# A change to a kernel

A Trainium2 kernel in raw Bass. Each change is traced through the code before it is run; then its result is given, and at the end why.

## The inputs

From the reference program:

~~~python
D_MODEL = 1024
BATCH = 1
SEQ = 256
DEPTH = 2
GRID_W = 64
HEAD_DIM = 64
EPS = 1e-6
ROPE_THETA = 10000.0
Q_BLOCK = 128
NEG_INF = -1e30
NA_HEADS = 4
NA_WIN_ROWS = 8
NA_WIN_COLS = 16
GQA_Q_HEADS = 6
GQA_KV_HEADS = 2
DIL_GROUPS = ((128, 1), (512, 4), (2048, 16))
DIL_HEADS_PER_GROUP = 2
DIL_HEADS = len(DIL_GROUPS) * DIL_HEADS_PER_GROUP
QA_W = NA_HEADS * HEAD_DIM
QB_W = GQA_Q_HEADS * HEAD_DIM
QC_W = DIL_HEADS * HEAD_DIM
KA_W = NA_HEADS * HEAD_DIM
KB_W = GQA_KV_HEADS * HEAD_DIM
KC_W = DIL_HEADS * HEAD_DIM
Q_W = QA_W + QB_W + QC_W
KV_W = KA_W + KB_W + KC_W
N_BRANCHES = 3
GATE_W = N_BRANCHES * D_MODEL
IN_W = Q_W + 2 * KV_W + GATE_W
BR_A = NA_HEADS * HEAD_DIM
BR_B = GQA_Q_HEADS * HEAD_DIM
BR_C = DIL_HEADS_PER_GROUP * HEAD_DIM
BRANCH_W = BR_A + BR_B + BR_C
FFN_DIM = 2816
N_EXPERTS = 8
TOP_K = 2
EXPERT_DIM = 3584
kernel_name = 'hybrid_gated_mixer_encoder'
_drawn_inputs = setup_inputs
def setup_inputs(seed: int = 0) -> dict:
    key = jax.random.key(seed)
    ks = jax.random.split(key, 12)
    n_dense = (DEPTH + 1) // 2
    n_moe = DEPTH // 2
    f32 = jnp.float32
    nrm = jax.random.normal
    x = nrm(ks[0], (BATCH, SEQ, D_MODEL), f32)
    norm_gains = 1.0 + 0.1 * nrm(ks[1], (DEPTH, 2, D_MODEL), f32)
    w_in = nrm(ks[2], (DEPTH, D_MODEL, IN_W), f32) * D_MODEL ** -0.5
    qk_gains = 1.0 + 0.1 * nrm(ks[3], (DEPTH, 3, 2, HEAD_DIM), f32)
    na_rpb = 0.1 * nrm(ks[4], (DEPTH, NA_HEADS, 2 * NA_WIN_ROWS - 1, 2 * NA_WIN_COLS - 1), f32)
    branch_scale = jnp.concatenate([
        jnp.full((BR_A,), BR_A ** -0.5, f32),
        jnp.full((BR_B,), BR_B ** -0.5, f32),
        jnp.full((BR_C,), BR_C ** -0.5, f32)])
    w_branch = nrm(ks[5], (DEPTH, BRANCH_W, D_MODEL), f32) * branch_scale[None, :, None]
    w_out = nrm(ks[6], (DEPTH, D_MODEL, D_MODEL), f32) * D_MODEL ** -0.5
    ffn_w_gu = nrm(ks[7], (n_dense, D_MODEL, 2 * FFN_DIM), f32) * D_MODEL ** -0.5
    ffn_w_down = nrm(ks[8], (n_dense, FFN_DIM, D_MODEL), f32) * FFN_DIM ** -0.5
    moe_router = nrm(ks[9], (n_moe, D_MODEL, N_EXPERTS), f32) * D_MODEL ** -0.5
    moe_w_gu = nrm(ks[10], (n_moe, N_EXPERTS, D_MODEL, 2 * EXPERT_DIM), f32) * D_MODEL ** -0.5
    moe_w_down = nrm(ks[11], (n_moe, N_EXPERTS, EXPERT_DIM, D_MODEL), f32) * EXPERT_DIM ** -0.5
    return {'x': x, 'norm_gains': norm_gains, 'w_in': w_in, 'qk_gains': qk_gains,
            'na_rpb': na_rpb, 'w_branch': w_branch, 'w_out': w_out,
            'ffn_w_gu': ffn_w_gu, 'ffn_w_down': ffn_w_down, 'moe_router': moe_router,
            'moe_w_gu': moe_w_gu, 'moe_w_down': moe_w_down}
def setup_inputs(seed=0):
    import zlib
    import numpy as np
    out = dict(_drawn_inputs(seed))
    spreads = {}
    factors = {}
    for name, (base, spread) in spreads.items():
        noise = np.random.default_rng([zlib.crc32(name.encode()), seed]).standard_normal(out[name].shape)
        drawn = base * np.exp(spread * noise) if base else spread * noise
        out[name] = __import__('jax').numpy.asarray(drawn.astype(out[name].dtype))
    for name, factor in factors.items():
        out[name] = (out[name] * factor).astype(out[name].dtype)
    return out
~~~

## The kernel

This version passes the check below. Parts that the changes do not touch are left out, as marked.

~~~python
from contextlib import ExitStack
import numpy as np
import concourse.bass as bass
from concourse import mybir
F32 = mybir.dt.float32
F32R = mybir.dt.float32r
I32 = mybir.dt.int32
ALU = mybir.AluOpType
ACT = mybir.ActivationFunctionType
AX_X = mybir.AxisListType.X
P = 128
SEQ, D_MODEL, DEPTH = 256, 1024, 2
BLOCKS = SEQ // P
DC = D_MODEL // P
HEAD = 64
# ... lines 16 to 18 left out
SCALE = HEAD ** -0.5
# ... lines 20 to 27 left out
Q_HEADS = NA_HEADS + GQA_Q + DIL_HEADS
# ... lines 29 to 40 left out
TILE = 2048
# ... lines 42 to 51 left out
DENSE_RING = 6
MOE_RING = 14
HI_RING = 3
SCATTER_BANKS = (2, 3, 6, 7)
C_IDENT = 0
# ... lines 57 to 95 left out
    for layer in range(DEPTH):
        tiles += [("qkv", layer, n) for n in range(QKV_TILES)]
# ... lines 98 to 117 left out
DENSE = dense_tiles()
MOE = moe_tiles()
ND = len(DENSE)
PLACE = {t: n for n, t in enumerate(DENSE)}
WIDTH = [OC * 256 if kind == "branch" else TILE for kind, _, _ in DENSE] + [TILE] * len(MOE)
MOE_PLACE = {t: j for j, t in enumerate(MOE)}
def build(nc, x_in, norm_gains, w_in, qk_gains, na_rpb, w_branch, w_out, ffn_w_gu, ffn_w_down,
# ... lines 125 to 135 left out
    with ExitStack() as ctx:
        def sb(name, cols, dt=F32, scope=ctx):
            return scope.enter_context(nc.sbuf_tensor(name, [P, cols], dt))
        def sb_split(name, cols):
            with ExitStack() as scope:
                raw = sb(name, cols, F32, scope)
            return raw, sb(name + "_lo", cols, F32R)
        def sem(name):
            return ctx.enter_context(nc.semaphore(name))
        bank = [ctx.enter_context(nc.psum_tensor(f"bank{i}", [P, 512], F32)) for i in range(8)]
# ... lines 146 to 153 left out
        gain_rows = sb("gain_rows", P)
        gainT = sb("gainT", 2 * DEPTH * DC)
# ... lines 156 to 159 left out
        rstd = sb("rstd", BLOCKS)
# ... lines 161 to 182 left out
        raw_slot = [raw[:, :] for raw, _ in slots]
        lo_slot = [lo[:, :] for _, lo in slots]
        hi_slot = [w_hi[:, s * TILE:(s + 1) * TILE] for s in range(HI_RING)]
# ... lines 186 to 192 left out
        hT = [pair(a_hi, a_lo, DC * SEQ, SEQ), pair(b_hi, b_lo, DC * SEQ, SEQ)]
# ... lines 194 to 209 left out
        gains = gainT[:, :].rearrange("p (k c) -> p k c", c=DC)
# ... lines 211 to 216 left out
        ident = cst[:, C_IDENT:C_IDENT + P]
# ... lines 218 to 243 left out
        x_loaded, ident_loaded, gains_loaded, cst_loaded = [sem(f"x_block{b}_loaded") for b in range(BLOCKS)], sem("ident_loaded"), sem("gains_loaded"), sem("cst_loaded")
        router_loaded, router_hi_ready, router_ready = sem("router_loaded"), sem("router_hi_ready"), sem("router_ready")
        logitsT_done, logitsT_ready = sem("logitsT_done"), sem("logitsT_ready")
        qk_gain_loaded, bias_loaded = sem("qk_gain_loaded"), sem("bias_loaded")
        slot_landed = [sem(f"slot{i}_landed") for i in range(MOE_RING)]
        hi_ready = sem("hi_ready")
        lo_ready = sem("lo_ready")
        w_used = sem("w_used")
        gainT_done, gainT_ready = sem("gainT_done"), sem("gainT_ready")
# ... lines 253 to 258 stand in the diff
        qk_ready = sem("qk_ready")
        qkT_done = sem("qkT_done")
        qkT_ready = [sem("qkT_even_ready"), sem("qkT_odd_ready")]
        gate_copied = sem("gate_copied")
        score_done, score_masked = sem("score_done"), sem("score_masked")
        max_ready, exp_done = sem("max_ready"), sem("exp_done")
        probT_done, probT_ready = sem("probT_done"), sem("probT_ready")
        prob_ready, pv_done, oT_hi_ready, oT_ready = sem("prob_ready"), sem("pv_done"), sem("oT_hi_ready"), sem("oT_ready")
        sigmoid_done, y_done, y_read = sem("sigmoid_done"), sem("y_done"), sem("y_read")
        merged_sum, merged_hi_ready, merged_ready = sem("merged_sum"), sem("merged_hi_ready"), sem("merged_ready")
        residual_done, x_ready = sem("residual_done"), sem("x_ready")
        ffn_silu_done, ffn_act_ready = sem("ffn_silu_done"), sem("ffn_act_ready")
        logits_done, gap_ready, gap_exp, sel_ready, rank_done, most_ready = (
            sem("logits_done"), sem("gap_ready"), sem("gap_exp"), sem("sel_ready"), sem("rank_done"), sem("most_ready"))
        choose_ready, weigh_ready, picked_done, picked_ready = (
            sem("weigh_ready"), sem("choose_ready"), sem("picked_done"), sem("picked_ready"))
        picked_hi, act_hi = sem("picked_hi"), sem("act_hi")
        gain_row_loaded, h_scaled = sem("gain_row_loaded"), sem("h_scaled")
        banks_read = sem("banks_read")
        placeT_done, placeT_ready = sem("placeT_done"), sem("placeT_ready")
        silu_done, act_ready, actT_done, actT_ready = sem("silu_done"), sem("act_ready"), sem("actT_done"), sem("actT_ready")
        y_hi_ready, y_ready, scattered = sem("y_hi_ready"), sem("y_ready"), sem("scattered")
        dve_step = sem("dve_step")
        pool_step = sem("pool_step")
        expert_rank = sem("expert_rank")
# ... lines 284 to 289 stand in the diff
            return item * MOE_TILES + (ND + j + 1)
        def ffn_bank(s, g):
            return bank[g] if s == 0 else bank[4 + 2 * (s % 2) + g]
        def o_place(u):
            col = UNITS[u][2]
            return slice(col % P, col % P + HEAD), col // P
        def moe_slot(j):
            return slot_order[j % MOE_RING]
        def split_hi(act, n, landed, raw, free):
            act.wait_ge(*landed)
            if free is not None:
                act.wait_ge(w_used, free)
            nc.scalar.copy(hi_slot[n % HI_RING][:, 0:WIDTH[n]], raw[:, 0:WIDTH[n]]).then_inc(hi_ready, 1)
        def split_lo(eng, n, slot, hi_count, begun=False):
            eng.wait_ge(hi_ready, hi_count)
            cols = slice(WIDTH[n] // 2 if begun else 0, WIDTH[n])
            raw, hi, lo = [v[:, cols] for v in (raw_slot[slot], hi_slot[n % HI_RING], lo_slot[slot])]
            eng.tensor_tensor(lo, raw, hi, ALU.subtract).then_inc(lo_ready, 1)
        class Splitter:
            def __init__(self, eng, part):
                self.eng, self.part, self.next, self.next_moe, self.begun = eng, part, 0, 0, False
            def dense(self, upto):
                for n in range(self.next, min(upto, ND)):
                    slot = n % DENSE_RING
                    if self.part == "hi":
                        split_hi(self.eng, n, (slot_landed[slot], 16 * (n // DENSE_RING + 1)), raw_slot[slot],
                                 n - HI_RING + 1 if n >= HI_RING else None)
                    else:
                        split_lo(self.eng, n, slot, n + 1, self.begun)
                    self.next, self.begun = n + 1, False
            def dense_half(self, upto):
                self.dense(upto - 1)
                n = self.next
                if n < upto and not self.begun:
                    self.eng.wait_ge(hi_ready, n + 1)
                    cols = slice(0, WIDTH[n] // 2)
# ... lines 326 to 356 left out
        def _(sp):
            def source(kind, layer, n):
                def rows(w):
                    return w.rearrange("(c p) n -> p c n", p=P)
                if kind == "qkv":
                    col = n // 2 * COLS
                    return rows(w_in[layer])[:, n % 2 * 4:n % 2 * 4 + 4, col:col + COLS]
                if kind == "gate":
                    return rows(w_in[layer])[:, :, QKV_W + n * 256:QKV_W + (n + 1) * 256]
                if kind == "branch":
                    return rows(w_branch[layer])[:, :, n * 256:(n + 1) * 256]
                if kind == "out":
                    return rows(w_out[layer])[:, 2 * n:2 * n + 2, :]
                if kind == "d":
# ... lines 371 to 383 stand in the diff
                    sp.dma_start(attn_cst[:, :], constants[:, C_BAND:]).then_inc(cst_loaded, 16)
                    sp.dma_start(cst[:, C_TRI:], constants[:, C_TRI:C_BAND]).then_inc(cst_loaded, 16)
                    sp.dma_start(router, moe_router[0].rearrange("(c p) e -> p c e", p=P)).then_inc(router_loaded, 16)
                src = source(*tile)
                dst = raw_slot[n % DENSE_RING][:, 0:int(np.prod(src.shape[1:]))]
                if n >= DENSE_RING:
                    sp.wait_ge(w_used, n - DENSE_RING + 1)
                sp.dma_start(dst.rearrange("p (c n) -> p c n", c=src.shape[1]), src)\
                    .then_inc(slot_landed[n % DENSE_RING], 16)
            def load_tile(j, e):
                kind, f, half = MOE[j]
                if kind == "d":
                    w = moe_w_down[0, e].rearrange("(c p) n -> p c n", p=P)
                    src = w[:, f * JB + 2 * half:f * JB + 2 * half + 2, :]
                else:
                    col = f * COLS + (EXPERT_DIM if kind == "u" else 0)
                    w = moe_w_gu[0, e].rearrange("(c p) n -> p c n", p=P)
                    src = w[:, 4 * half:4 * half + 4, col:col + COLS]
                slot = moe_slot(j)
                sp.dma_start(raw_slot[slot].rearrange("p (c n) -> p c n", c=src.shape[1]), src)\
                    .then_inc(slot_landed[slot], 16)
            def load_first(before, e):
                for j in range(MOE_RING):
                    sp.wait_ge(w_used, moe_used(before, MOE_TILES - MOE_RING + j))
                    load_tile(j, e)
            def load_rest(item, e):
                for j in range(MOE_RING, MOE_TILES):
                    sp.wait_ge(w_used, moe_used(item, j - MOE_RING))
                    load_tile(j, e)
            def load_round(first_item):
                with sp.Fori(0, EXPERTS - 1) as e:
# ... lines 415 to 417 left out
            for j in range(MOE_RING):
                slot = slot_order[j]
                if slot < DENSE_RING:
                    sp.wait_ge(w_used, ND - DENSE_RING + dense_order.index(slot) + 1)
                elif slot < DENSE_RING + attn_slots:
                    sp.wait_ge(oT_ready, DEPTH * NU)
                else:
                    sp.wait_ge(merged_ready, DEPTH * DC)
                load_tile(j, 0)
            load_round(0)
            if OVER:
                sp.wait_ge(most_ready, 1)
# ... lines 430 to 434 left out
            sp.wait_ge(x_final, 1)
            sp.dma_start(out.rearrange("(b p) n -> p b n", p=P), x).then_inc(stored, 16)
            sp.wait_ge(stored, 16)
        @block.gpsimd
        def _(pool):
# ... lines 440 to 458 left out
            def norm_power(k):
                for b in range(BLOCKS):
# ... lines 461 to 463 left out
                    nc.gpsimd.tensor_tensor(rstd[:, b:b + 1], first, neg_half[:, 0:1], ALU.pow).then_inc(rstd_ready, 1)
            def head_power(layer, lo, hi, pieces):
# ... lines 466 to 468 left out
                half = neg_half[:, 0:BLOCKS * (hi - lo)].rearrange("p (b h) -> p b h", b=BLOCKS)
                nc.gpsimd.tensor_tensor(hr[:, :, lo:hi], v, half, ALU.pow).then_inc(head_rstd_ready, 1)
            def rope_tables(layer):
# ... lines 472 to 477 left out
                for br in range(2):
                    groups = 2 if br == 0 else 1
                    w = HEAD // groups // 2
                    for qk in range(2):
                        kind = 2 * br + qk
                        g = qkg[:, br + 1, qk, :]
                        nc.gpsimd.tensor_tensor(tab[:, kind, 0], rope_cs[:, br, 0],
                                                g.unsqueeze(1).broadcast_to([P, BLOCKS, HEAD]), ALU.mult)
                        for half in range(2):
                            for gr in range(groups):
                                a = gr * 2 * w + half * w
                                c = gr * 2 * w + (1 - half) * w
                                last = nc.gpsimd.tensor_tensor(
                                    tab[:, kind, 1, :, a:a + w], rope_cs[:, br, 1, :, a:a + w],
                                    g[:, c:c + w].unsqueeze(1).broadcast_to([P, BLOCKS, w]), ALU.mult)
                last.then_inc(tab_ready, 1)
            def bias_mask(layer):
                pool.wait_ge(bias_loaded, 16 * BLOCKS * 2 * NA_HEADS * (layer + 1))
                v = bias_sb[:, :].rearrange("p (n c) -> p n c", c=GRID_W)
                nc.gpsimd.tensor_tensor(v, v, colmask.unsqueeze(1).broadcast_to([P, v.shape[1], GRID_W]),
                                        ALU.add).then_inc(bias_ready, 1)
            for layer in range(DEPTH):
# ... lines 500 to 505 stand in the diff
                head_power(layer, Q_HEADS, QK_HEADS, 8)
                bias_mask(layer)
                if layer + 1 < DEPTH:
                    pool.wait_ge(score_masked, len(MASKED_TILES) * (layer + 1))
                    load_bias(layer + 1)
                norm_power(2 * layer + 1)
            pool.wait_ge(gain_row_loaded, 16)
            pool.wait_ge(xT_done, 4 * 2 * DEPTH)
            for b in range(BLOCKS):
                nc.gpsimd.tensor_tensor(h[:, b, :], h[:, b, :], gain_row, ALU.mult).then_inc(h_scaled, 1)
        @block.scalar
        def _(act):
            gains_by_layer = qk_gains.rearrange("l a b d -> l (a b d)")
            split = Splitter(act, "hi")
            def norm_squares(k):
                for b in range(BLOCKS):
                    if k == 0:
                        act.wait_ge(x_loaded[b], 16)
                    for half in range(2):
                        if k:
                            act.wait_ge(x_ready, 4 * (k - 1) + 2 * b + half + 1)
                            act.wait_ge(rstd_ready, BLOCKS * k)
# ... lines 528 to 541 stand in the diff
                for i in range(QKV_TILES):
                    n, b = i // 2, i % 2
                    last_tile = used(layer, "qkv", 2 * n + 1)
                    split.dense(last_tile + 2)
                    if b == 0:
# ... lines 547 to 556 left out
                    if 0 < width < COLS:
                        nc.scalar.copy(qk_sb[:, b, n * COLS:QK_W], bank[i % 4][:, 0:width])
                        nc.scalar.copy(v_sb[:, b, 0:COLS - width], bank[i % 4][:, width:]).then_inc(qkv_copied, 1)
                    elif width:
                        nc.scalar.copy(qk_sb[:, b, n * COLS:(n + 1) * COLS], bank[i % 4][:, :]).then_inc(qkv_copied, 1)
                    else:
                        nc.scalar.copy(v_sb[:, b, n * COLS - QK_W:(n + 1) * COLS - QK_W],
                                       bank[i % 4][:, :]).then_inc(qkv_copied, 1)
            def gate_out(layer, p):
                last_tile = used(layer, "gate", p)
                split.dense(last_tile + 1)
                act.wait_ge(w_used, last_tile)
                nc.scalar.copy(gatesT[:, 2 * p:2 * p + 2, :].rearrange("p i t -> p (i t)"),
                               bank[4 + p % 2][:, :]).then_inc(gate_copied, 1)
            def exponents(layer, u):
# ... lines 572 to 574 left out
                for b in range(BLOCKS):
                    if kind == "B":
                        s = next(i for i, t in enumerate(SCORE_TILES) if t == (u, 0))
                        src, scale = bank[s % 3][:, b * SEQ:(b + 1) * SEQ], SCALE
                    else:
                        src, scale = score_area[:, b * n:(b + 1) * n], 1.0
                    last = nc.scalar.activation(prob_area[:, b * n:(b + 1) * n], src, ACT.Exp,
                                                bias=nmax[:, u, b:b + 1], scale=scale,
                                                accum_out=esum[:, u, b:b + 1])
                last.then_inc(exp_done, 1)
            def probT_out(layer, u):
                for g in range(len(UNITS[u][0])):
                    s = SCORE_TILES.index((u, g))
# ... lines 588 to 590 left out
                    nc.scalar.copy(probT[:, 2 * g:2 * g + 2, :].rearrange("p c t -> p (c t)"),
                                   bank[6 + s % 2][:, :]).then_inc(probT_ready, 1)
            def oT_hi_part(layer, u):
                rows, chunk = o_place(u)
                act.wait_ge(pv_done, NU * layer + u + 1)
                nc.scalar.copy(oT[0][rows, chunk, :], bank[3][rows, 0:SEQ]).then_inc(oT_hi_ready, 1)
            def sigmoid(layer, m):
                v = gatesT[:, m:3 * DC:DC, :]
                nc.scalar.activation(v, v, ACT.Sigmoid).then_inc(sigmoid_done, 1)
            def merged_hi_part(layer, m):
                act.wait_ge(merged_sum, DC * layer + m + 1)
# ... lines 602 to 609 stand in the diff
                    act.wait_ge(qk_ready, 4 * (layer + 1))
                    act.dma_start(qk_gain[:, :], gains_by_layer[layer + 1].partition_broadcast(P))\
                        .then_inc(qk_gain_loaded, 16)
                for p in range(EARLY_PAIRS):
                    gate_out(layer, p)
                for g in range(1, QKT_PAIRS, 2):
                    act.wait_ge(qkT_done, QKT_PAIRS * layer + g + 1)
                    nc.scalar.copy(qkT[:, 2 * g:2 * g + 2, :].rearrange("p c t -> p (c t)"),
                                   bank[QKT_BANKS[g % 4]][:, :]).then_inc(qkT_ready[1], 1)
                for u in range(NU + 1):
                    if u:
                        probT_out(layer, u - 1)
                    split.dense(used(layer, "gate", GATE_AT[u][-1] // 2) + 1)
# ... lines 623 to 633 left out
                split.dense(used(layer, "branch", 1))
                sigmoid(layer, 1)
                for m in range(2, DC):
                    if m % 2 == 0:
                        split.dense(used(layer, "branch", m // 2 - 1) + (3 if m == 4 else 2))
# ... lines 639 to 644 left out
                if layer == DEPTH - 1:
                    act.wait_ge(merged_ready, DEPTH * DC)
# ... lines 647 to 670 left out
            def expert(item, e, more):
                def act_hi_part(f):
# ... lines 673 to 675 left out
                    nc.scalar.copy(actT[0][:, f % 2].rearrange("p j t -> p (j t)"), bank[6][:, :]).then_inc(act_hi, 1)
# ... lines 677 to 692 left out
                for g in range(2):
                    nc.scalar.activation(y_hi[:, g * 512:(g + 1) * 512], bank[g][:, :], ACT.Copy,
                                         scale=slot_weight).then_inc(y_hi_ready, 1)
# ... lines 696 to 698 left out
            passes(act, first_picks, expert)
        @block.vector
        def _(dve):
            steps = [0]
            def own(ins):
# ... lines 704 to 723 stand in the diff
                    last.then_inc(hT_ready, 1)
            def head_sums(layer, i):
                n, b = i // 2, i % 2
                heads = min(8, QK_HEADS - 8 * n)
                dve.wait_ge(square_done, 8 * layer + i + 1)
# ... lines 729 to 731 left out
            def rotate(src, dst, kind, groups, b):
# ... lines 733 to 736 left out
                nc.vector.tensor_tensor(ra, src, tab[:, kind, 0, b].unsqueeze(1).broadcast_to([P, heads, HEAD]), ALU.mult)
                for gr in range(groups):
                    for half in range(2):
                        a = gr * 2 * w + half * w
                        c = gr * 2 * w + (1 - half) * w
                        last = nc.vector.tensor_tensor(
                            rb[:, :, a:a + w], src[:, :, c:c + w],
                            tab[:, kind, 1, b, a:a + w].unsqueeze(1).broadcast_to([P, heads, w]), ALU.mult)
# ... lines 745 to 751 left out
            def qk_norm_rope(layer, qk, splits_to):
# ... lines 753 to 756 left out
                lo = 0 if qk == 0 else Q_HEADS
# ... lines 758 to 769 left out
            def masked_scores(layer, u):
                tiles, _, _, kind = UNITS[u]
                n = len(tiles) * SEQ
                if kind != "B":
# ... lines 774 to 795 left out
                    dve.wait_ge(score_masked, len(MASKED_TILES) * layer + MASKED_TILES.index(s) + 1)
                    nc.vector.tensor_reduce(nmax[:, u, :], score_area[:, 0:BLOCKS * n].rearrange("p (b k) -> p b k", b=BLOCKS),
                                            AX_X, ALU.max, negate=True).then_inc(max_ready, 1)
                else:
# ... lines 800 to 803 left out
                    nc.vector.tensor_scalar(nmax[:, u, :], nmax[:, u, :], SCALE, None, ALU.mult).then_inc(max_ready, 1)
# ... lines 805 to 812 left out
            def oT_lo_part(layer, u):
                rows, chunk = o_place(u)
                dve.wait_ge(oT_hi_ready, NU * layer + u + 1)
                nc.vector.tensor_tensor(oT[1][rows, chunk, :], bank[3][rows, 0:SEQ], oT[0][rows, chunk, :],
                                        ALU.subtract).then_inc(oT_ready, 1)
            def merge(layer, m):
# ... lines 819 to 827 left out
                nc.vector.tensor_tensor(gate_y[s], ab[:, :].rearrange("p (b t) -> p b t", b=2),
                                        gatesT[:, m:2 * DC:DC, :], ALU.mult)
                nc.vector.tensor_tensor(gate_yc[s], c[:, 0:SEQ], gatesT[:, 2 * DC + m, :], ALU.mult).then_inc(y_read, 1)
# ... lines 831 to 833 left out
            def merged_lo_part(layer, m):
                dve.wait_ge(merged_hi_ready, DC * layer + m + 1)
                nc.vector.tensor_tensor(mergedT[1][:, m, :], gate_sum[m % 2], mergedT[0][:, m, :], ALU.subtract)\
                    .then_inc(merged_ready, 1)
            def split_router():
# ... lines 839 to 841 left out
                nc.vector.tensor_tensor(router_lo[:, :], router_sb[:, :], router_hi[:, :], ALU.subtract).then_inc(router_ready, 1)
# ... lines 843 to 845 left out
                        dve.wait_ge(residual_done, 3 * k + i + 1)
                    else:
                        dve.wait_ge(w_used, last_tile)
                    v = x[:, i // 2, (i % 2) * 512:(i % 2 + 1) * 512]
                    nc.vector.tensor_tensor(v, v, bank[i][:, :], ALU.add).then_inc(x_ready, 1)
# ... lines 851 to 857 stand in the diff
                    if i == 5:
                        qk_norm_rope(layer, 0, used(layer, "qkv", 7) + 1)
                split.dense(used(layer, "qkv", QKV_TILES - 1) + 2)
                qk_norm_rope(layer, 1, used(layer, "gate", 0) + 1)
                split.dense(used(layer, "gate", EARLY_PAIRS - 1))
# ... lines 863 to 866 left out
                split.dense(used(layer, "gate", EARLY_PAIRS - 1) + 1)
                for u in range(NU + 1):
                    if u < NU:
                        masked_scores(layer, u)
                        if len(GATE_AT[u]) > 1:
                            split.dense(used(layer, "gate", GATE_AT[u][-1] // 2) + 1)
# ... lines 873 to 876 left out
                    else:
                        split.dense(tile_after)
                    if u:
                        oT_lo_part(layer, u - 1)
                for m in range(0, DC, 2):
                    last = m == DC - 2
                    split.dense(used(layer, "branch", m // 2) + (2 if last else 1))
                    merge(layer, m)
                    merge(layer, m + 1)
                    if not last:
                        split.dense(used(layer, "branch", m // 2) + 2)
# ... lines 888 to 893 left out
                if layer % 2 == 0:
                    for s in range(FFN_STEPS):
# ... lines 896 to 904 left out
                        hi, lo = [v[:, s % 2].rearrange("p j t -> p (j t)") for v in ffn_actT]
                        own(nc.vector.tensor_copy(hi, ffn_act[s % 2]))
                        nc.vector.tensor_tensor(lo, ffn_act[s % 2], hi, ALU.subtract).then_inc(ffn_act_ready, 1)
# ... lines 908 to 928 left out
            nc.vector.tensor_tensor(gap, v1, v0, ALU.subtract).then_inc(gap_ready, 1)
# ... lines 930 to 949 left out
            def weigh_tokens(item, e):
                dve.wait_ge(choose_ready, item + 1)
                nc.vector.tensor_tensor(weigh, choose, over_slots(gate_x[:, e, :]), ALU.mult).then_inc(weigh_ready, 1)
            def picked_lo_part(item, g):
                hi, lo = [v[:, 4 * g:4 * g + 4, :].rearrange("p c t -> p (c t)") for v in pickedT]
                dve.wait_ge(picked_hi, item * 2 + (g + 1))
                nc.vector.tensor_tensor(lo, bank[4 + g][:, :], hi, ALU.subtract).then_inc(picked_ready, 1)
# ... lines 957 to 964 left out
            def expert(item, e, more):
                def act_product(f):
# ... lines 967 to 970 left out
                    nc.vector.tensor_tensor(moe_act[f % 2], moe_act[f % 2], bank[3][:, :], ALU.mult).then_inc(act_ready, 1)
                def act_split(f):
                    if f < FBLOCKS - 1:
                        split.moe(item, MOE_PLACE[("g", f + 1, 1)] + 1 + 2)
                    hi, lo = [v[:, f % 2].rearrange("p j t -> p (j t)") for v in actT]
                    dve.wait_ge(act_hi, item * FBLOCKS + f + 1)
                    nc.vector.tensor_tensor(lo, bank[6][:, :], hi, ALU.subtract).then_inc(actT_ready, 1)
# ... lines 978 to 1000 left out
                for g in range(2):
                    col = slice(g * 512, (g + 1) * 512)
                    dve.wait_ge(y_hi_ready, item * 2 + (g + 1))
                    nc.vector.scalar_tensor_tensor(out=y_lo[:, col], in0=bank[g][:, :], scalar=slot_weight,
                                                   in1=y_hi[:, col], op0=ALU.mult, op1=ALU.subtract).then_inc(y_ready, 1)
# ... lines 1006 to 1018 left out
        def _(pe):
            def parts(n, slot, c, width):
                return [v[:, 0:width].rearrange("p (c n) -> p c n", c=c) for v in (hi_slot[n % HI_RING], lo_slot[slot])]
            def dense_tile(kind, layer, i, chunks):
                n = PLACE[(kind, layer, i)]
                pe.wait_ge(lo_ready, n + 1)
                return parts(n, n % DENSE_RING, chunks, WIDTH[n])
            def moe_tile(item, kind, f, half, chunks):
                j = MOE_PLACE[(kind, f, half)]
                n = ND + j
                pe.wait_ge(lo_ready, item * MOE_TILES + (n + 1))
                return parts(n, moe_slot(j), chunks, TILE)
            def product(place, lhs, rhs, first, last):
# ... lines 1032 to 1043 stand in the diff
                            pe.wait_ge(h_ready, 2 * BLOCKS * k + 2 * b + c // 4 + 1)
                        last = nc.tensor.transpose(bank[4 + c % 4][:, (c // 4) * SEQ + b * P:(c // 4) * SEQ + (b + 1) * P],
                                                   h[:, b, c * P:(c + 1) * P], ident)
                        if b == BLOCKS - 1 and c >= 4:
                            last.then_inc(xT_done, 1)
# ... lines 1049 to 1052 left out
            def scores(layer, u):
                for g, (qc, kc, half) in enumerate(UNITS[u][0]):
                    s = SCORE_TILES.index((u, g))
                    if s >= 3:
# ... lines 1057 to 1059 left out
                        else:
                            pe.wait_ge(score_masked, len(MASKED_TILES) * layer + MASKED_TILES.index(s - 3) + 1)
                    rows = slice(half * HEAD, (half + 1) * HEAD)
                    for b in range(BLOCKS):
                        last = nc.tensor.matmul(bank[s % 3][:, b * SEQ:(b + 1) * SEQ], qkT[rows, qc, b * P:(b + 1) * P],
                                                qkT[rows, kc, :], start=True, stop=True)
                    last.then_inc(score_done, 1)
            def prob_transposes(layer, u):
# ... lines 1068 to 1070 left out
                for g in range(len(tiles)):
                    s = SCORE_TILES.index((u, g))
                    if s >= 2:
                        pe.wait_ge(probT_ready, NS * layer + s - 1)
                    for kc in range(2):
                        for b in range(BLOCKS):
                            col = b * n + g * SEQ + kc * P
                            last = nc.tensor.transpose(bank[6 + s % 2][:, kc * SEQ + b * P:kc * SEQ + (b + 1) * P],
                                                       prob_area[:, col:col + P], ident)
                    last.then_inc(probT_done, 1)
            def values(layer, u):
                vcols = UNITS[u][1]
                pe.wait_ge(probT_ready, NS * layer + SCORE_TILES.index((u, len(vcols) - 1)) + 1)
                if NU * layer + u:
                    pe.wait_ge(oT_ready, NU * layer + u)
                rows, _ = o_place(u)
                project(bank[3][rows, 0:SEQ],
                        lambda c: v_sb[:, c % 2, vcols[c // 2]:vcols[c // 2] + HEAD],
                        lambda c: probT[:, c, :], 2 * len(vcols)).then_inc(pv_done, 1)
            def attention(layer):
# ... lines 1091 to 1097 stand in the diff
                                pe.wait_ge(qkv_copied, QKV_TILES * layer + i - 3)
# ... lines 1099 to 1106 stand in the diff
                                last.then_inc(qkv_done, 1)
                        last.then_inc(w_used, 1)
                gate_w = [None]
                def gates(i):
                    p, j = i // 2, i % 2
                    if j == 0:
                        gate_w[0] = dense_tile("gate", layer, p, DC)
# ... lines 1114 to 1125 left out
                for g in range(QKT_PAIRS):
# ... lines 1127 to 1131 left out
                    for c in range(2):
                        for b in range(BLOCKS):
                            last = nc.tensor.transpose(bank[QKT_BANKS[g % 4]][:, c * SEQ + b * P:c * SEQ + (b + 1) * P],
                                                       qk_sb[:, b, (2 * g + c) * P:(2 * g + c + 1) * P], ident)
# ... lines 1136 to 1151 left out
                def branch(n):
                    w = dense_tile("branch", layer, n, OC)
                    for j in range(2):
# ... lines 1155 to 1158 left out
                        for i in (0, 2, 1):
                            place, (lo, hi) = places[i], chunks[i]
                            for c in range(lo, hi):
                                if m == 0 and c == o_place(NU - 1)[1]:
                                    pe.wait_ge(oT_ready, NU * (layer + 1))
                                last = product(place, (w[0][:, c, j * P:(j + 1) * P], w[1][:, c, j * P:(j + 1) * P]),
                                               (oT[0][:, c, :], oT[1][:, c, :]), c == lo, c == hi - 1)
                        last.then_inc(w_used if j else y_done, 1)
                def project_out(n):
                    w = dense_tile("out", layer, n, 2)
# ... lines 1169 to 1175 left out
            def rows_product(actT, w, chunks, first, last):
                for i in range(4):
                    tok, col = slice(i // 2 * P, (i // 2 + 1) * P), slice(i % 2 * 512, (i % 2 + 1) * 512)
# ... lines 1179 to 1184 left out
            def dense_ffn(layer):
                def gate_up(s):
                    for g, kind in enumerate("gu"):
                        w = dense_tile(kind, layer, s, DC)
                        if s >= 2 and g == 0:
                            pe.wait_ge(ffn_act_ready, s - 1)
# ... lines 1191 to 1197 stand in the diff
                        last.then_inc(w_used, 1)
                def down(s):
                    w = dense_tile("d", layer, s, 2)
                    pe.wait_ge(ffn_act_ready, s + 1)
                    act = [v.rearrange("p s j t -> p (s j) t") for v in ffn_actT]
                    rows_product(act, w, (2 * (s % 2), 2 * (s % 2) + 1), s == 0, s == FFN_STEPS - 1)
                for s in range(FFN_STEPS):
                    gate_up(s)
                    if s:
# ... lines 1207 to 1220 stand in the diff
            pe.wait_ge(logitsT_ready, 1)
            for b in range(BLOCKS):
                last = nc.tensor.transpose(bank[0][:, SEQ + b * EXPERTS:SEQ + (b + 1) * EXPERTS],
                                           logitsT[:, b * P:(b + 1) * P], ident[0:EXPERTS, 0:EXPERTS])
# ... lines 1225 to 1244 left out
            def expert(item, e, more):
                def up(kind, f):
                    for half in range(2):
                        w = moe_tile(item, kind, f, half, 4)
                        if f == 0 and kind == "g":
                            pe.wait_ge(picked_ready, item * 2 + half + 1)
                        if f == 0 and half == 0:
                            pe.wait_ge(banks_read, item * 4 + 1 + "gu".index(kind))
# ... lines 1253 to 1257 left out
                        for c in range(4):
                            rows = 4 * half + c
# ... lines 1260 to 1336 left out
        for r, parts in enumerate(([row, row, col, col], [line, line])):
# ... lines 1338 to 1363 left out
~~~

## The check

Each version is built for the chip and then run in the instruction-level simulator with its race detector on. The run must end, and the outputs must be finite and agree with the reference within bounds. A version can fail by a data race, a semaphore race, a deadlock, NaN or inf, wrong values, a read of memory that it has not written, or a refusal by the build. The simulator fills memory that was never written with NaN and refuses most reads of bytes that still belong to an earlier tile.

## Change 1, to the kernel above

~~~diff
--- before.py
+++ after.py
@@ -253,6 +253,8 @@
         sumsq_done, rstd_ready = sem("sumsq_done"), sem("rstd_ready")
         h_ready, xT_done = sem("h_ready"), sem("xT_done")
         hT_hi_ready, hT_ready = sem("hT_hi_ready"), sem("hT_ready")
+        half_tile_landed, half_hi_ready, half_lo_ready = sem("half_tile_landed"), sem("half_hi_ready"), sem("half_lo_ready")
+        first_hT_hi, first_hT = sem("first_hT_hi"), sem("first_hT")
         qkv_done, square_done, ss_done, qkv_copied = sem("qkv_done"), sem("square_done"), sem("ss_done"), sem("qkv_copied")
         head_rstd_ready = sem("head_rstd_ready")
         tab_ready, bias_ready = sem("tab_ready"), sem("bias_ready")
@@ -284,6 +286,12 @@
         x_final, stored = sem("x_final"), sem("stored")
         block = ctx.enter_context(nc.Block())
         OVER = ROUNDS > 1
+        HALF_TILE = [slice(i * TILE // 2, (i + 1) * TILE // 2) for i in range(2)]
+        FIRST_ORDER = [(b, c) for half in range(2) for b in range(BLOCKS) for c in range(4 * half, 4 * half + 4)]
+        def first_bank(b, c):
+            return bank[4 + 2 * b + c % 2][:, c // 2 * P:(c // 2 + 1) * P]
+        def later_norm(k):
+            return DC * (k - 1)
         def used(layer, kind, i):
             return PLACE[(kind, layer, i)] + 1
         def moe_used(item, j):
@@ -371,13 +379,22 @@
                     return rows(ffn_w_down[layer])[:, 2 * n:2 * n + 2, :]
                 col = n * FFN_COLS + (FFN if kind == "u" else 0)
                 return rows(ffn_w_gu[layer])[:, :, col:col + FFN_COLS]
-            for b in range(BLOCKS):
+            def load_block(b):
                 sp.dma_start(x[:, b, :], x_in[b * P:(b + 1) * P, :]).then_inc(x_loaded[b], 16)
+            def load_half(i, landed):
+                sp.dma_start(raw_slot[0][:, HALF_TILE[i]].rearrange("p (c n) -> p c n", c=2),
+                             source(*DENSE[0])[:, 2 * i:2 * i + 2, :]).then_inc(landed, 16)
+            load_block(0)
             sp.dma_start(cst[:, C_IDENT:C_TRI], constants[:, C_IDENT:C_TRI]).then_inc(ident_loaded, 16)
+            load_half(0, half_tile_landed)
+            load_block(1)
             sp.dma_start(gain_rows[0:2 * DEPTH * DC, :], norm_gains.rearrange("l k (c p) -> (l k c) p", p=P))\
                 .then_inc(gains_loaded, 16)
+            load_half(1, slot_landed[0])
             for n, tile in enumerate(DENSE):
-                if n == 2:
+                if n == 0:
+                    continue
+                if n == DENSE_RING:
                     gains_by_layer = qk_gains.rearrange("l a b d -> l (a b d)")
                     sp.dma_start(qk_gain[:, :], gains_by_layer[0].partition_broadcast(P))\
                         .then_inc(qk_gain_loaded, 16)
@@ -500,6 +517,7 @@
                 first = PLACE[("qkv", layer, 0)]
                 norm_power(2 * layer)
                 if layer == 0:
+                    pool.wait_ge(slot_landed[DENSE_RING - 1], 16)
                     load_bias(0)
                 rope_tables(layer)
                 head_power(layer, 0, Q_HEADS, 4)
@@ -528,14 +546,28 @@
                         cols = slice(half * 512, (half + 1) * 512)
                         nc.scalar.activation(h[:, b, cols], x[:, b, cols], ACT.Square, scale=D_MODEL ** -0.5,
                                              accum_out=sumsq[:, 2 * b + half:2 * b + half + 1]).then_inc(sumsq_done, 1)
+                    if k == 0:
+                        act.wait_ge(*((slot_landed[0], 16) if b else (half_tile_landed, 16)))
+                        nc.scalar.copy(hi_slot[0][:, HALF_TILE[b]], raw_slot[0][:, HALF_TILE[b]])\
+                            .then_inc(hi_ready if b else half_hi_ready, 1)
+            def first_hT_hi_part():
+                split.next = 1
+                act.wait_ge(gainT_ready, 1)
+                for i, (b, c) in enumerate(FIRST_ORDER):
+                    if i == 8:
+                        split.dense(2)
+                    if c == 0:
+                        act.wait_ge(xT_done, 2 * b + 2)
+                    elif c >= 2:
+                        act.wait_ge(first_hT, FIRST_ORDER.index((b, c - 2)) + 1)
+                    nc.scalar.activation(hT[0][0][:, c, b * P:(b + 1) * P], first_bank(b, c),
+                                         ACT.Copy, scale=gains[:, 0, c:c + 1]).then_inc(first_hT_hi, 1)
             def hT_hi(k):
                 for c in range(DC):
                     if c < 4:
                         act.wait_ge(xT_done, 4 * k + c + 1)
                     else:
-                        act.wait_ge(hT_ready, DC * k + c - 3)
-                    if k == 0 and c == 0:
-                        act.wait_ge(gainT_ready, 1)
+                        act.wait_ge(hT_ready, later_norm(k) + c - 3)
                     nc.scalar.activation(hT[k % 2][0][:, c, :], bank[4 + c % 4][:, c // 4 * SEQ:(c // 4 + 1) * SEQ],
                                          ACT.Copy, scale=gains[:, k, c:c + 1]).then_inc(hT_hi_ready, 1)
             def qkv_out(layer):
@@ -602,8 +634,11 @@
                 nc.scalar.copy(mergedT[0][:, m, :], gate_sum[m % 2]).then_inc(merged_hi_ready, 1)
             for layer in range(DEPTH):
                 norm_squares(2 * layer)
-                split.dense(PLACE[("qkv", layer, 0)] + 1)
-                hT_hi(2 * layer)
+                if layer == 0:
+                    first_hT_hi_part()
+                else:
+                    split.dense(PLACE[("qkv", layer, 0)] + 1)
+                    hT_hi(2 * layer)
                 qkv_out(layer)
                 if layer + 1 < DEPTH:
                     act.wait_ge(tab_ready, layer + 1)
@@ -704,20 +739,38 @@
                 steps[0] += 1
                 ins.then_inc(dve_step, 1)
                 dve.wait_ge(dve_step, steps[0])
+            def scale_block(k, b):
+                dve.wait_ge(rstd_ready, BLOCKS * k + b + 1)
+                for half in range(2):
+                    cols = slice(half * 512, (half + 1) * 512)
+                    nc.vector.tensor_scalar(h[:, b, cols], x[:, b, cols], rstd[:, b:b + 1], None, ALU.mult)\
+                        .then_inc(h_ready, 1)
+            def half_lo(i):
+                dve.wait_ge(hi_ready if i else half_hi_ready, 1)
+                raw, hi, lo = [v[:, HALF_TILE[i]] for v in (raw_slot[0], hi_slot[0], lo_slot[0])]
+                nc.vector.tensor_tensor(lo, raw, hi, ALU.subtract).then_inc(lo_ready if i else half_lo_ready, 1)
+            def first_norm():
+                scale_block(0, 0)
+                dve.wait_ge(gainT_done, 1)
+                nc.vector.tensor_copy(gainT[:, :], bank[0][:, 0:2 * DEPTH * DC]).then_inc(gainT_ready, 1)
+                dve.wait_ge(gainT_ready, 1)
+                half_lo(0)
+                for i, (b, c) in enumerate(FIRST_ORDER):
+                    if i == 4:
+                        half_lo(1)
+                        split.next = 1
+                        scale_block(0, 1)
+                    if i == 8:
+                        split.dense(2)
+                    dve.wait_ge(first_hT_hi, i + 1)
+                    nc.vector.scalar_tensor_tensor(
+                        out=hT[0][1][:, c, b * P:(b + 1) * P], in0=first_bank(b, c), scalar=gains[:, 0, c:c + 1],
+                        in1=hT[0][0][:, c, b * P:(b + 1) * P], op0=ALU.mult, op1=ALU.subtract).then_inc(first_hT, 1)
             def norm_apply(k):
                 for b in range(BLOCKS):
-                    dve.wait_ge(rstd_ready, BLOCKS * k + b + 1)
-                    for half in range(2):
-                        cols = slice(half * 512, (half + 1) * 512)
-                        nc.vector.tensor_scalar(h[:, b, cols], x[:, b, cols], rstd[:, b:b + 1], None, ALU.mult)\
-                            .then_inc(h_ready, 1)
-                if k == 0:
-                    dve.wait_ge(gainT_done, 1)
-                    nc.vector.tensor_copy(gainT[:, :], bank[0][:, 0:2 * DEPTH * DC]).then_inc(gainT_ready, 1)
-                    dve.wait_ge(gainT_ready, 1)
-                    split.dense(1)
+                    scale_block(k, b)
                 for c in range(DC):
-                    dve.wait_ge(hT_hi_ready, DC * k + c + 1)
+                    dve.wait_ge(hT_hi_ready, later_norm(k) + c + 1)
                     last = nc.vector.scalar_tensor_tensor(
                         out=hT[k % 2][1][:, c, :], in0=bank[4 + c % 4][:, c // 4 * SEQ:(c // 4 + 1) * SEQ],
                         scalar=gains[:, k, c:c + 1], in1=hT[k % 2][0][:, c, :], op0=ALU.mult, op1=ALU.subtract)
@@ -851,7 +904,10 @@
             split = Splitter(dve, "lo")
             for layer in range(DEPTH):
                 first = PLACE[("qkv", layer, 0)]
-                norm_apply(2 * layer)
+                if layer == 0:
+                    first_norm()
+                else:
+                    norm_apply(2 * layer)
                 for i in range(8):
                     split.dense(used(layer, "qkv", i // 2 * 2 + 1) + 2)
                     head_sums(layer, i)
@@ -1032,12 +1088,19 @@
                 nc.tensor.matmul(place, lhs[0], rhs[0], start=first, stop=False)
                 nc.tensor.matmul(place, lhs[0], rhs[1], start=False, stop=False)
                 return nc.tensor.matmul(place, lhs[1], rhs[0], start=False, stop=last)
+            def gain_transpose():
+                pe.wait_ge(ident_loaded, 16)
+                pe.wait_ge(gains_loaded, 16)
+                rows = 2 * DEPTH * DC
+                nc.tensor.transpose(bank[0][:, 0:rows], gain_rows[0:rows, :], ident[0:rows, 0:rows]).then_inc(gainT_done, 1)
+            def first_transposes(b):
+                for c in range(DC):
+                    if c % 4 == 0:
+                        pe.wait_ge(h_ready, 2 * b + c // 4 + 1)
+                    last = nc.tensor.transpose(first_bank(b, c), h[:, b, c * P:(c + 1) * P], ident)
+                    if c >= DC - 2:
+                        last.then_inc(xT_done, 1)
             def norm_transposes(k):
-                if k == 0:
-                    pe.wait_ge(ident_loaded, 16)
-                    pe.wait_ge(gains_loaded, 16)
-                    rows = 2 * DEPTH * DC
-                    nc.tensor.transpose(bank[0][:, 0:rows], gain_rows[0:rows, :], ident[0:rows, 0:rows]).then_inc(gainT_done, 1)
                 for b in range(BLOCKS):
                     for c in range(DC):
                         if c % 4 == 0:
@@ -1091,7 +1154,12 @@
                 x_hi, x_lo = hT[0]
                 for n in range(QKV_TILES // 2):
                     for half in range(2):
-                        w = dense_tile("qkv", layer, 2 * n + half, 4)
+                        begin = layer == 0 and n == 0
+                        if begin and half == 0:
+                            pe.wait_ge(half_lo_ready, 1)
+                            w = parts(0, 0, 4, TILE)
+                        else:
+                            w = dense_tile("qkv", layer, 2 * n + half, 4)
                         for b in range(BLOCKS):
                             i = 2 * n + b
                             if i >= 4 and half == 0:
@@ -1099,8 +1167,13 @@
                             for c in range(4):
                                 rows = 4 * half + c
                                 tok = slice(b * P, (b + 1) * P)
-                                if n == 0 and b == 0:
-                                    pe.wait_ge(hT_ready, DC * 2 * layer + rows + 1)
+                                if begin:
+                                    pe.wait_ge(first_hT, FIRST_ORDER.index((b, rows)) + 1)
+                                    if rows == 2 and b == 0:
+                                        first_transposes(1)
+                                        pe.wait_ge(lo_ready, 1)
+                                elif n == 0 and b == 0:
+                                    pe.wait_ge(hT_ready, later_norm(2 * layer) + rows + 1)
                                 last = product(bank[i % 4][:, :], (x_hi[:, rows, tok], x_lo[:, rows, tok]),
                                                (w[0][:, c, :], w[1][:, c, :]), rows == 0, rows == DC - 1)
                             if half and b == 0:
@@ -1191,7 +1264,7 @@
                         for j in range(2):
                             for c in range(DC):
                                 if s == 0 and g == 0 and j == 0:
-                                    pe.wait_ge(hT_ready, DC * (2 * layer + 1) + c + 1)
+                                    pe.wait_ge(hT_ready, later_norm(2 * layer + 1) + c + 1)
                                 last = product(ffn_bank(s, g)[:, j * SEQ:(j + 1) * SEQ],
                                                (w[0][:, c, j * P:(j + 1) * P], w[1][:, c, j * P:(j + 1) * P]),
                                                (hT[1][0][:, c, :], hT[1][1][:, c, :]), c == 0, c == DC - 1)
@@ -1207,14 +1280,18 @@
                         down(s - 1)
                 down(FFN_STEPS - 1)
             for layer in range(DEPTH):
-                norm_transposes(2 * layer)
+                if layer == 0:
+                    gain_transpose()
+                    first_transposes(0)
+                else:
+                    norm_transposes(2 * layer)
                 attention(layer)
                 norm_transposes(2 * layer + 1)
                 if layer % 2 == 0:
                     dense_ffn(layer)
             pe.wait_ge(router_ready, 1)
             for c in range(DC):
-                pe.wait_ge(hT_ready, DC * (2 * DEPTH - 1) + c + 1)
+                pe.wait_ge(hT_ready, later_norm(2 * DEPTH - 1) + c + 1)
                 last = product(bank[0][0:EXPERTS, 0:SEQ], [v[:, c, :] for v in router_parts],
                                [v[:, c, :] for v in hT[1]], c == 0, c == DC - 1)
             last.then_inc(logitsT_done, 1)
~~~

### Trace

1. The hunks in order.
- Semaphores: adds `half_tile_landed`, `half_hi_ready`, `half_lo_ready`, `first_hT_hi`, `first_hT`.
- Helpers: `HALF_TILE` (columns 0..1023 and 1024..2047), `FIRST_ORDER`, `first_bank` (banks 4..7), `later_norm(k) = 8(k-1)`.
- SP: x block 0, identity, half 0 of dense tile 0, x block 1, gains, half 1; the constants move from n == 2 to n == 6.
- Pool: a wait on `slot_landed[5]` before `load_bias(0)`.
- Scalar: two half copies into `hi_slot[0]` inside `norm_squares(0)`; `first_hT_hi_part`; `hT_hi` recounts.
- Vector: `scale_block`, `half_lo`, `first_norm`; `norm_apply` recounts.
- PE: `gain_transpose`, `first_transposes`; the first qkv waits change; three `hT_ready` waits recount.

2. SP loads. `source(*DENSE[0])[:, 2 * i:2 * i + 2, :]` is [128, 2, 512], and `raw_slot[0][:, HALF_TILE[i]]` is 1024 columns, viewed as c=2. `dense_tiles` appends qkv first, so DENSE[0] is ("qkv", 0, 0). Chunks 0,1 fill half 0 and chunks 2,3 fill half 1, which matches `parts(0, 0, 4, TILE)`. Can `slot_landed[0]` lose its count? Half 1 gives 16 and n=6 takes it to 32; `split_hi` for n=6 waits 16*(6//6+1)=32. Half 0 has its own semaphore, so the two half loads in flight do not share one, the trap the Trainium skill's DMA page warns of.

3. Is the n=6 load into slot 0 ordered after half 0 landed? SP waits `w_used` 1. PE raises it after the matmuls on tile 0, which waited `half_lo_ready`, raised by Vector after `half_hi_ready`, raised by Scalar after `half_tile_landed`. Ordered.

4. The constants at n == 6 are issued before `sp.wait_ge(w_used, n - DENSE_RING + 1)`, and n=1..5 have no wait. Their consumers can only be delayed, not blocked by PE progress. The consumers' own waits stand partly in lines left out, but those were needed for a DMA at n == 2 too.

5. Pool's `slot_landed[DENSE_RING - 1], 16`. Tile 5 is loaded without a wait, so it ends. Could n=11's increments meet it? n=11 waits `w_used` 6, which follows tile 5's full landing, so the first 16 are always tile 5's. `norm_power(0)` stands before this wait, so the norm is not held up.

6. Halves of tile 0. Scalar for b=0: squares, wait `half_tile_landed` 16, copy columns 0..1023, `half_hi_ready` 1. For b=1: wait `slot_landed[0]` 16, copy 1024..2047, `hi_ready` 1. Does the low part overwrite raw bytes still being read? `sb_split` frees raw before allocating lo, so the two look to share bytes; `half_lo(0)` writes columns 0..1023 only after `half_hi_ready`, and Scalar's second copy reads the other columns. `half_lo(1)` waits `hi_ready` 1. Each Vector write then covers just its own elements, at their own positions, as `split_lo` does.

7. Counts of the splitters. `split.next = 1` on both; Scalar's `dense(2)` at i == 8 handles n=1 and makes `hi_ready` 2; Vector's `split_lo` for n=1 waits `hi_ready` 2 and makes `lo_ready` 2. `dense_tile` for n=1 waits `lo_ready` 2. Tile 3 reuses `hi_slot[0]` and waits `w_used` 1. All agree. Both `split` names are bound before these functions are called.

8. PSUM in the first norm. Indices: (0,0..3)=0..3, (1,0..3)=4..7, (0,4..7)=8..11, (1,4..7)=12..15. Bank is 4+2b+c%2, column c//2*128, at most 512 columns: fits. Could Scalar and Vector meet in one bank? Item 0 bank 4, item 1 bank 5; item 2 (bank 4) waits `first_hT` 1, so Vector has left it. Items 4 and 5 are the first in banks 6 and 7. Item 8 (0,4) bank 4 waits index(0,2)+1=3; the last earlier Vector read of bank 4 is item 2. Item 12 waits 7 (item 6 done), item 13 waits 8, item 15 waits index(1,5)+1=14. Each bank's Vector read ends before Scalar's next read there. In the other direction Vector item i waits `first_hT_hi` i+1, and the next Scalar item in that bank waits on Vector.

9. PE against those readers. `first_transposes(0)` raises `xT_done` at c=6 and 7, to 2; Scalar at (0,0) waits 2, so all writes to banks 4,5 are finished. Block 1 takes it to 4; (1,0) waits 4. Between, PE writes banks 6,7 while the readers are in 4,5. The qkv products go to banks 0,1. The gain transpose in bank 0 is read by Vector before `gainT_ready`, and PE's first product waits `first_hT` 1, later on Vector after its own wait. The transposes fall in the middle of bank 0's open accumulation but land in other banks, and a `first_mm` clears only its own 2 KiB bank, as the Trainium skill's PSUM page says.

10. Is there a cycle? PE: gain transpose, transposes(0) with `h_ready` 1 and 2, both from `scale_block(0, 0)`, which precedes Vector's `gainT_done` wait. PE waits `half_lo_ready`, then `first_hT` 1, 2, 3 for rows 0..2, then runs transposes(1). Vector needs items 0..3, Scalar item 3 needs `first_hT` 2: free of PE. Vector then does `half_lo(1)`, `scale_block(0, 1)` giving `h_ready` 3 and 4, which transposes(1) awaits. PE's `lo_ready` 1 is earlier on Vector. Items 4..7 need `xT_done` 4, already passed by PE. b=1 rows 0..3 wait 5..8. Half 1 waits `lo_ready` 2: Scalar reaches i == 8 after item 7, whose wait is index(1,1)+1=6, and tile 1 has landed by itself. Rows 4..7 wait 9..12, then 13..16. No cycle.

11. Are operands written before use? x_hi and x_lo at `[:, rows, tok]` are written under the same c and b slice; PE's wait on (b, rows) covers Vector's write and, through `first_hT_hi`, Scalar's. `gains` is waited by Scalar and by Vector itself. `h` squares are overwritten by `scale_block` after `rstd_ready`, which follows `sumsq_done`. Vector's stt has one PSUM tensor input, legal.

12. Recounts. `h_ready` still gains 4 and `xT_done` 4 in norm 0, so `norm_transposes(1)` and Pool's 16 hold. `hT_ready` and `hT_hi_ready` skip norm 0: k=1 starts at 0, k=2 at 8, k=3 at 16; Scalar, Vector, qkv in layer 1 (8+rows+1), ffn (c+1) and router (16+c+1) use `later_norm`. Could a left-out line still use the old count? Those lines are unseen; every printed use is converted.

13. Later users of banks 4..7 come after PE's `first_hT` 16 wait, so all first-norm reads are done.

14. Weighing: no printed line gives a race, a stall or a wrong count. The riskiest access is PE writing banks 6,7 and Scalar reading them, closed by `act.wait_ge(xT_done, 2 * b + 2)`; next the in-place half split, closed by `half_hi_ready`. The residual risk is a `hT_ready` wait out of sight. The forecast is a pass.

Verdict before the run: it passes the check (chance of passing: 88 in 100).

### Result

The version passed the check. It also gave the right result on a Trainium2 chip.

## Why change 1 passed

A near version failed with a data race:

~~~text
PsumBankConflict: PSUM bank conflict (core 0): DVE READ(bank4) and the earlier Activation READ(bank4) both use PSUM bank 4, partitions 0-31, and nothing orders them: the earlier instruction is Activation instruction #10 and engine DVE is only synchronized with Activation instructions through #7.
Prior Instruction I-1284 : ACT Activation out=[dt.float32r@a_hi_set+768:[[2048, 128], [1, 128]]] in=[dt.float32@bank4_set+384:[[512, 128], [1, 128]], 0, dt.float32@gainT_set+3:[[32, 128], [1, 1]], 0] func=ActivationFunctionType.Copy  update:S[first_hT_hi]++1
[cut]
~~~

From that version to this one:

~~~diff
--- before.py
+++ after.py
@@ -290,5 +290,5 @@
         FIRST_ORDER = [(b, c) for half in range(2) for b in range(BLOCKS) for c in range(4 * half, 4 * half + 4)]
         def first_bank(b, c):
-            return bank[4 + 2 * b + c // 4][:, c % 4 * P:(c % 4 + 1) * P]
+            return bank[4 + 2 * b + c % 2][:, c // 2 * P:(c // 2 + 1) * P]
         def later_norm(k):
             return DC * (k - 1)
@@ -557,6 +557,8 @@
                     if i == 8:
                         split.dense(2)
-                    if c % 4 == 0:
-                        act.wait_ge(xT_done, 2 * b + c // 4 + 1)
+                    if c == 0:
+                        act.wait_ge(xT_done, 2 * b + 2)
+                    elif c >= 2:
+                        act.wait_ge(first_hT, FIRST_ORDER.index((b, c - 2)) + 1)
                     nc.scalar.activation(hT[0][0][:, c, b * P:(b + 1) * P], first_bank(b, c),
                                          ACT.Copy, scale=gains[:, 0, c:c + 1]).then_inc(first_hT_hi, 1)
@@ -1097,5 +1099,5 @@
                         pe.wait_ge(h_ready, 2 * b + c // 4 + 1)
                     last = nc.tensor.transpose(first_bank(b, c), h[:, b, c * P:(c + 1) * P], ident)
-                    if c % 4 == 3:
+                    if c >= DC - 2:
                         last.then_inc(xT_done, 1)
             def norm_transposes(k):
~~~

Scalar and Vector read the same transposed block from PSUM, and Scalar runs ahead. The Trainium skill's PSUM page counts two reads of one bank and quadrant by two engines as a collision, so those reads need an order.

In the near version `c // 4` put blocks c=0..3 of block row 0 all in bank 4, and Scalar waited only for `xT_done`. The message shows it: Activation #10 writes `a_hi_set+768` from `bank4_set+384`, which is b=0, c=3, while Vector is synchronized through #7, three reads earlier, so c=0. Vector's read is thus likely that of c=0.

Here `c % 2` alternates the bank. `act.wait_ge(first_hT, FIRST_ORDER.index((b, c - 2)) + 1)` holds Scalar until Vector has finished the previous block in that bank: c=2 waits 1, c=3 waits 2, (0,4) waits 3, (1,4) waits 7. In the other direction Vector waits `first_hT_hi` i + 1.

Because each bank now holds both early and late c, the two `xT_done` increments moved to c=6 and c=7, and Scalar waits `2 * b + 2`, so PE has finished both banks before either is read.

The trace in hindsight. Step 8 decided it: it asked whether Scalar and Vector can meet in a bank and closed it both ways; its waits (3, 7, 8, 14) recount correctly. Step 9 closed PE against the readers. Step 14 named PE's writes to banks 6 and 7 as the riskiest access, whereas the near version broke on the two reads of bank 4, which step 8 had covered.

Step 4 leaned on consumers in lines left out, step 6 guessed that raw and lo share bytes, and step 12 left open a `hT_ready` wait out of sight. The pass, in the simulator and on the chip, shows no fault from these in the runs made; the sharing of bytes itself stays unshown.

To carry over. When a change makes Scalar and Vector both read PSUM blocks in turn, list the bank of every block and check that each engine's next read in a bank waits for the other's previous one, reads against reads included.
